# A change to a kernel

A Trainium2 kernel in raw Bass. Each change is traced through the code before it is run; then its result is given, and at the end why.

## The inputs

From the reference program:

~~~python
D_MODEL = 2048
BATCH = 1
SEQ = 256
DEPTH = 1
GRID_W = 64
CTX_LEN = 256
EPS = 1e-6
CONV_DIM = D_MODEL // 2
CONV_WIDTH = 31
SGU_DIM = D_MODEL // 2
SGU_CHUNK = 128
SGU_GROUPS = SGU_DIM // 128
NA_HEAD_DIM = 64
NA_HEADS = (D_MODEL // 2) // NA_HEAD_DIM
NA_DIM = NA_HEADS * NA_HEAD_DIM
NA_KH = 8
NA_KW = 16
N_BRANCH = 3
D_FF = 4 * D_MODEL
Q_OFF = 2 * CONV_DIM + 2 * SGU_DIM
K_OFF = Q_OFF + NA_DIM
V_OFF = K_OFF + NA_DIM
G_OFF = V_OFF + NA_DIM
IN_DIM = G_OFF + N_BRANCH * D_MODEL
NEG_INF = -1e30
DEPTH_2 = 2
CHUNK = 64
N_META = 16
Q_BLOCK = 128
N_MIXERS = 2
RMS_EPS = 1e-6
DA_HEADS = 8
DA_HEAD_DIM = D_MODEL // (2 * DA_HEADS)
DA_V_DIM = 2 * DA_HEAD_DIM
ROPE_THETA = 500000.0
ROPE_DIM = DA_HEAD_DIM // 4
POOL_WINDOWS = (2, 4, 8, 16)
POOL_GROUPS = len(POOL_WINDOWS)
POOL_GROUP_DIM = D_MODEL // POOL_GROUPS
N_ATTN_LAYERS = (DEPTH_2 + 1) // 2
N_POOL_LAYERS = DEPTH_2 // 2
_drawn_inputs = setup_inputs
def setup_inputs(seed=0):
    out = dict(first_inputs(seed))
    for name, value in second_inputs(seed + 1).items():
        if name != "x":
            out[name + "_2"] = value
    return out
def setup_inputs(seed=0):
    import zlib
    import numpy as np
    out = dict(_drawn_inputs(seed))
    spreads = {}
    factors = {'norm1_g': 2.981,
     'b_in': 7.701,
     'conv_b': 27.21,
     'conv_ln_g': 14.56,
     'conv_ln_b': 64.0,
     'sgu_ln_g': 6.454,
     'sgu_ln_b': 25.197,
     'sgu_b': 3.323,
     'na_rpb': 6.906,
     'b_o': 27.452,
     'b_ff1': 19.225,
     'b_ff2': 26.368,
     'attn_lambda_q1_2': 8.0,
     'norm2_g': 3.82}
    for name, (base, spread) in spreads.items():
        noise = np.random.default_rng([zlib.crc32(name.encode()), seed]).standard_normal(out[name].shape)
        drawn = base * np.exp(spread * noise) if base else spread * noise
        out[name] = jnp.asarray(drawn.astype(out[name].dtype))
    for name, factor in factors.items():
        out[name] = (out[name] * factor).astype(out[name].dtype)
    return out
~~~

## The kernel

This version passes the check below. Parts that the changes do not touch are left out, as marked.

~~~python
from contextlib import ExitStack
import numpy as np
import concourse.bass as bass
from concourse import mybir
F32 = mybir.dt.float32
F32R = mybir.dt.float32r
ALU = mybir.AluOpType
ACT = mybir.ActivationFunctionType
AX = mybir.AxisListType
D = 2048
T = 256
NM = 16
L = T + NM
LP = 288
KU = 8
NRAW = 4
NSPLIT = 5
AHEAD = 3
MOD0 = (0, 4, 1, 5, 2, 6, 3, 7)
WHOLE = (2, 5)
NEARLY, NLEAD = 48, 4
NSTART = 64 + NLEAD
# ... lines 23 to 29 stand in the diff
VECS = [("c", 16), ("cc", 16), ("b_mod", 96), ("n1g", 16), ("n2g", 16), ("b_in", 104), ("conv_b", 8),
        ("cln_g", 8), ("cln_b", 8), ("conv_w", 248), ("sln_g", 8), ("sln_b", 8), ("b_o", 16),
        ("b_ff1", 64), ("b_ff2", 16), ("fin_g", 16), ("pre_g", 32), ("post_g", 32), ("sub_g", 2),
        ("p_scale", 16), ("lam", 4)]
VOFF = {}
_at = 0
for _n, _w in VECS:
    VOFF[_n] = _at
    _at += _w
NVEC = _at
C_ID, C_MASK, C_COS, C_SIN, C_ONE, C_EPS = 0, 128, 192, 192 + L, 192 + 2 * L, 193 + 2 * L
NCONST = 194 + 2 * L
SC, HB, BQ, G1, G1C, G2M, LAMC, SG, PB, FP = 0, 32, 136, 144, 160, 176, 192, 196, 200, 216
SQ = dict(sgv=0, cv=8, n2=16, s=32, on=64, z=80, pin=96, z2=112)
ADD = dict(sgv_m=0, sgv=8, cv_m=16, cv=24, n2=32, s=48, on=80, z=96, pin=111, z2=127)
MEAN = dict(x=0, ctx=1, sgv_m=2, sgv=3, cv_m=4, cv=5, n2=6, s1=7, s2=8, on=9, z=17, pin=18, z2=19)
CHUNKS = {L: (0, 128, L - 128), T: (NM, L - 128)}
MCOL = 288
LAST = (5, 10, 14, 16)
ROW = dict(x=0, ctx=1, sgv_m=2, sgv=3, cv_m=4, cv=5, s1=6, on=7, z=15, z2=16)
SGU_TICKS, PIN_TICKS = 7, 6
def conv_steps(t):
    return t % 2 if 26 <= t < 42 + SGU_TICKS else 2 + t % 2
CONV_TICKS, _n = 0, 0
while _n < 248:
    _n += conv_steps(CONV_TICKS)
    CONV_TICKS += 1
GATES = (72, 88, 56)
class Count:
    def __init__(self, sem):
        self.sem, self.n = sem, 0
    def up(self):
        self.n += 1
        return self.sem, 1
class Bank:
    def __init__(self, ap):
        self.ap, self.free = ap, None
class Ticks:
    def __init__(self):
        self.active = []
    def spawn(self, task):
        self.active.append(task)
        return task
    def tick(self):
        for task in list(self.active):
            if next(task, Ticks) is Ticks:
                self.active.remove(task)
    def finish(self, *tasks):
        for task in tasks:
            while task in self.active:
                self.tick()
def unit_plan():
    plan = []
    def full(name, m, kh=2):
        for h in range(kh):
            plan.append((name, m, h))
    def lead(name, m, h0=0):
        for h in range(2):
            for j in range(4):
                plan.append((name, m + j, h0 + h))
    mod = [("mod", nb, q) for nb in MODS for q in range(8)]
    mod0 = [("mod0" if q in WHOLE else "mods", nb, q) for nb in MOD0 for q in range(8)]
    plan += mod0[:NEARLY]
    for j in range(NLEAD):
        plan.append(("w_in", 40 + j, 0))
        plan += mod0[NEARLY + 8 * j:NEARLY + 8 * j + 8]
    for j in range(NLEAD):
        plan.append(("w_in", 40 + j, 1))
    for m in list(range(40 + NLEAD, 56)) + list(range(32, 40)) + list(range(24, 32)):
        full("w_in", m)
    for m in range(8):
        full("w_in", m)
        full("w_in", 8 + m)
    for m in range(16, 24):
        full("w_in", m)
    for g0, name in ((72, "w_sgu"), (88, "w_na"), (56, "w_conv")):
        for m in range(16):
            full("w_in", g0 + m)
            full(name, m, 1)
    for m in range(16):
        full("w_o", m)
    for c in range(4):
        if c == 0:
            lead("w_ff1", 0)
        for m in range(4 if c == 0 else 0, 16):
            full("w_ff1", 16 * c + m)
        lead("w_ff2", 0, 2 * c)
        for m in range(4, 16):
            plan.append(("w_ff2", m, 2 * c))
            plan.append(("w_ff2", m, 2 * c + 1))
    kv, q, glu, sgu, ff1 = NSTART, *(plan.index(("w_in", m, 0)) for m in (32, 0, 56)), plan.index(("w_ff1", 0, 0))
    out = []
# ... lines 122 to 128 stand in the diff
    assert out.index(("mod", 15, 7)) < out.index(("w_o", 14, 0))
    plan = out
    for h in range(8):
        for m in (16 + 2 * h, 17 + 2 * h, 2 * h, 2 * h + 1, 32 + 2 * h, 33 + 2 * h, 48 + 2 * h, 49 + 2 * h):
            full("w_ain", m)
    lead("w_aout", 0)
    for m in range(4, 16):
        full("w_aout", m)
    lead("w_pin", 0)
    for m in range(4, 32):
        full("w_pin", m)
    for g in range(4):
        plan += [("w_grp", g, 0), ("w_grp", g, 1)]
    lead("w_pout", 0)
    for m in range(4, 16):
        full("w_pout", m)
    return plan
def early_times(plan, lead):
    places = [i for i in range(NSTART) if plan[i][0] != "mod0"]
    at, n = [], 0
    for i in range(NSTART):
        seen = sum(p <= i for p in places)
        upto = min(len(places), seen + lead)
        at.append(places[n:upto])
        n = max(n, upto)
    return at
def split_times(plan):
    act, dve, later = {FIRST - 1: []}, {FIRST - 1: []}, []
    place, use, done = NSTART, NSTART, set()
    n = sum(name != "mod" for name, _, _ in plan[NSTART:])
    def ahead(j, limit):
        nonlocal place
        while place < len(plan) and place <= limit:
            if plan[place][0] != "mod":
                act[j].append(place)
            later.append(place)
            place += 1
    ahead(FIRST - 1, use + AHEAD)
    dve[FIRST - 1] += later[:AHEAD - 1]
    done.update(later[:AHEAD - 1])
    del later[:AHEAD - 1]
    for j in range(FIRST, FIRST + n):
        act[j], dve[j] = [], []
        while plan[use][0] == "mod":
            use += 1
        near = sum(plan[i][0] == "mod" for i in range(use, min(use + AHEAD + 3, len(plan))))
        dve[j] += later
        later.clear()
        ahead(j, use + AHEAD + min(near, 2))
        done.update(dve[j])
        while use not in done:
            dve[j].append(later[0])
            done.add(later.pop(0))
        use += 1
    return act, dve
def build(nc, ar, out_d):
    ctx = ExitStack()
    with ctx:
        def sem(name):
            return ctx.enter_context(nc.semaphore(name))
        def sb(name, shape, dt=F32, stack=ctx, side="left"):
            return stack.enter_context(nc.sbuf_tensor(name, shape, dt, side=side))
        vec = sb("vec", [128, NVEC])
        cst = sb("cst", [128, NCONST])
        modv = sb("modv", [128, 128])
        vt = sb("vt", [128, 256])
        H = sb("H", [128, 16, L])
        sb("front", [128, 8])
        msum = sb("msum", [128, 120], F32, ctx, "right")
        over = ExitStack()
        extra, under, upon = [], [], []
        for i in range(2):
            under.append(sb(f"under{i}", [128, 12, T], F32, over))
            extra.append(sb(f"raw{NRAW + i}", [128, KU * 128], F32, over))
            sb(f"beside{i}", [128, 16 * (LP - T)], F32, over)
        over.close()
        AH, AL = sb("AH", [128, 16, LP], F32R), sb("AL", [128, 16, LP], F32R)
        pad = sb("pad", [128, 16])
        rt, spare = pad[:, 0:4], pad[:, 4:5]
        raws = [sb(f"raw{i}", [128, KU * 128]) for i in range(NRAW)]
# ... lines 209 to 212 left out
        sb("after", [128, 128])
# ... lines 214 to 341 left out
        raw_at, load_no, before, loads, last = [], [], [], [0] * (NRAW + NEXTRA), {}
# ... lines 343 to 365 left out
        def mod_ends(j):
            return [plan[i][1] for i in dve_at.get(j, ()) if plan[i][0] == "mod" and plan[i][2] == 7]
# ... lines 368 to 390 left out
            unit = FIRST - 1
            def units(n):
                nonlocal unit
                for _ in range(n):
                    unit += 1
                    for _ in dve_at[unit]:
                        block_in()
            e.dma_start(vec[:, :], ar["vec"]).then_inc(s_vec, 16)
            for _ in range(3):
                block_in()
            e.dma_start(cst[:, :], ar["cst"]).then_inc(s_cst, 16)
            block_in()
            e.dma_start(H[:, :, NM:L], ar["x"]).then_inc(s_x, 16)
            for _ in range(4):
                block_in()
            e.dma_start(ctxv, ar["ctx"]).then_inc(s_ctx, 16)
            for _ in range(NSTART + NRAW + len(dve_at[FIRST - 1]) - 8):
                block_in()
            units(32 - NLEAD)
            e.dma_start(H[:, :, 0:NM], ar["meta"]).then_inc(s_meta, 16)
            e.wait_ge(s_vtok, 8)
            for h in range(2):
                bias_in(h)
            for n in range(38):
                units(1)
                u = n - 3
                if 0 <= u < 32 and u % 2 and 1 <= u // 2 < 15:
                    h = u // 2 + 1
                    e.wait_ge(s_bias, 2 * (h - 2) + 2)
                    bias_in(h)
            units(26)
            e.wait_ge(s_na, 16)
            e.dma_start(WS, ar["sgu_w"]).then_inc(s_ws, 16)
            e.dma_start(BSr, ar["sgu_b"].partition_broadcast(128)).then_inc(s_bs, 16)
            units(len(place_of) - unit - 1)
            for n, (k0, k1) in enumerate(zip((0, *LAST), LAST)):
                e.wait_ge(s_fin, n + 1)
                e.dma_start(out_d[:, k0:k1, :], Z[:, k0:k1, 0:T]).then_inc(s_out, 16)
            e.wait_ge(s_out, 16 * len(LAST))
        @block.tensor
        def _(e):
            ticks = Ticks()
            spawn, tick, finish = ticks.spawn, ticks.tick, ticks.finish
            bank = [Bank(p) for p in acc]
            s0, s1, tb, xb = Bank(S0), Bank(S1), Bank(TB), Bank(XB)
            unit_at, tile_at = -1, 0
            def opened(b):
                if b.free is not None:
                    e.wait_ge(*b.free)
                return b
            def unit(b, k0, parts, start, stop, ready=None):
                nonlocal unit_at
                unit_at += 1
                j = unit_at
                for nb in mod_ends(j):
                    spawn(mod_turn(nb))
                hi, lo = his[j % NSPLIT], los[j % NSPLIT]
                e.wait_ge(s_hi, j + 1)
                for k in range(KU):
                    if ready is not None:
                        ready(k0 + k)
                    many = len(parts(0)) > 1
                    for i, (xh, xl, o) in enumerate(parts(k0 + k)):
                        e.matmul(b.ap[:, o], hi[:, k, :], xh, start=start and k + i == 0, stop=False,
                                 skip_group_check=many)
                        e.matmul(b.ap[:, o], hi[:, k, :], xl, start=False, stop=False, skip_group_check=many)
                        if k + i == 0:
                            e.wait_ge(s_lo, j + 1)
                        mm = e.matmul(b.ap[:, o], los[j % NSPLIT][:, k, :], xh, start=False,
                                      stop=stop and k == KU - 1, skip_group_check=many)
                mm.then_inc(s_unit, 1)
                tick()
            def gemm(parts, free, n=2, ready=None):
                nonlocal tile_at
                b = opened(bank[tile_at % 4])
                tile_at += 1
                for i in range(n):
                    unit(b, KU * i, parts, i == 0, i == n - 1, ready)
                b.free = free
            def units_together(bs, k0, parts, start, stop, ready):
# ... lines 471 to 476 stand in the diff
                    for i, b in enumerate(bs):
                        hi, lo = his[(j0 + i) % NSPLIT], los[(j0 + i) % NSPLIT]
                        if k == 0:
                            e.wait_ge(s_hi, j0 + i + 1)
                        e.matmul(b.ap[:, o], hi[:, k, :], xh, start=start and k == 0, stop=False)
                        e.matmul(b.ap[:, o], hi[:, k, :], xl, start=False, stop=False)
                        if k == 0:
                            e.wait_ge(s_lo, j0 + i + 1)
                        mm = e.matmul(b.ap[:, o], lo[:, k, :], xh, start=False, stop=stop and k == KU - 1)
                        if k == KU - 1:
                            mm.then_inc(s_unit, 1)
                for _ in bs:
                    tick()
            def gemm_lead(parts, frees, ready, out=None, joint=(0, 0)):
                nonlocal tile_at
                bs = [bank[(tile_at + i) % 4] for i in range(4)]
                tile_at += 4
                for i in range(2):
                    if joint[i]:
                        if i == 0:
                            for b in bs[:joint[i]]:
                                opened(b)
                        units_together(bs[:joint[i]], KU * i, parts, i == 0, i == 1, ready)
                    for m, b in enumerate(bs):
                        if m >= joint[i]:
                            if i == 0:
                                opened(b)
                            unit(b, KU * i, parts, i == 0, i == 1, ready)
                        if i == 1:
                            b.free = frees(m)
                            if out is not None:
                                spawn(out(m))
            def mean(key, n, total=ssum, last=None):
                opened(xb)
                e.wait_ge(s_add, last)
                e.matmul(XB[:, 0:n], ones[:, :], sumv(total, n), start=True, stop=True).then_inc(s_mean, 1)
                xb.free = (s_root, MEAN[key] + 1) if key != "s2" else (s_l1, 1)
            def turned_mean(key, n, last, i):
                opened(xb)
                e.wait_ge(s_add, last)
                for c, t in enumerate(CHUNKS[n]):
                    e.matmul(XB[:, MCOL + c:MCOL + c + 1], ssum[:, t:t + 128], ones[:, 0:1], start=(c == 0),
                             stop=False, skip_group_check=True)
                e.wait_ge(s_sq, i + 1)
                for c, t in enumerate(CHUNKS[n]):
                    t -= L - n
                    mm = e.matmul(XB[:, MCOL + c:MCOL + c + 1], sqr[i % 2][:, max(t, 0):max(t, 0) + 128],
                                  ones[:, 0:1], start=False, stop=True, skip_group_check=True)
                mm.then_inc(s_mean, 1)
            def turned_back(n, times, free):
                e.wait_ge(s_rt, times)
                c1 = 0
                for c, t in enumerate(CHUNKS[n]):
                    c0, c1 = c1, t + 128 - (L - n)
                    mm = e.matmul(XB[:, c0:c1], rt[:, c:c + 1].broadcast_to([128, 128]),
                                  ident[:, 128 - (c1 - c0):128], start=True, stop=True)
                mm.then_inc(s_rb, 1)
                xb.free = free
            e.wait_ge(s_setup, 1)
            e.matmul(XB[:, 0:2], ones[:, :], vt[:, LAMC:LAMC + 2], start=True, stop=True).then_inc(s_lamp, 1)
            xb.free = (s_lame, 1)
            lat = lambda k: [(A1H[:, k, :], A1L[:, k, :], slice(0, T))]
            both = lambda k: [(A1H[:, k, :], A1L[:, k, :], slice(0, T)), (CH[:, k, :], CL[:, k, :], slice(T, 2 * T))]
            def norms():
                for c, key in enumerate(("x", "ctx")):
                    for _ in range(6 - 3 * c):
                        yield
                    opened(xb)
                    for k in range(16):
                        if k % 4 == 0:
                            e.wait_ge(s_sqx, 4 * c + k // 4 + 1)
                        mm = e.matmul(XB[:, 0:T], ones[:, :], squares[4 * c + k // 4][:, k % 4, :],
                                      start=(k == 0), stop=(k == 15))
                    mm.then_inc(s_mean, 1)
                    xb.free = (s_root, MEAN[key] + 1)
                    yield
            def mod0_turn(r):
                yield
                if r < 7:
                    yield
# ... lines 557 to 568 left out
            for i in range(NSTART):
                name, nb, q = plan[i]
                if name == "w_in":
                    b = opened(bank[nb - 40])
# ... lines 573 to 575 left out
                r = MOD0.index(nb)
# ... lines 577 to 587 left out
                else:
                    unit_at += 1
                    u = unit_at
# ... lines 591 to 604 left out
            def mod_turn(nb):
                yield
                opened(xb)
                n = MODS.index(nb) + 1
                e.wait_ge(s_mod, 8 * n)
                for j in range(4):
                    mm = e.transpose(XB[:, 128 * j:128 * j + 128], macc[n % 2][:, 128 * j:128 * j + 128], ident)
                mm.then_inc(s_modt, 1)
                xb.free = (s_modv, n)
                yield
# ... lines 615 to 751 left out
            for c in range(4):
                if c == 0:
                    gemm_lead(shifted, lambda m: (s_fr, m + 1), h_ready)
                    for m in range(4, RAWS):
                        gemm(shifted, (s_fr, m + 1))
                for m in range(RAWS if c == 0 else 0, 16):
                    gemm(normal, (s_fr, 16 * c + m + 1),
                         ready=(lambda k: e.wait_ge(s_nl, k + 1)) if c == 0 and m == RAWS else None)
# ... lines 760 to 866 left out
            for g in range(4):
                for mp in range(2):
                    unit_at += 1
                    j = unit_at
# ... lines 871 to 894 left out
        def _(e):
# ... lines 896 to 898 left out
            unit_at, n_sq, n_root = FIRST - 1, 0, 0
# ... lines 900 to 909 left out
            def units(n, more=0):
                nonlocal unit_at
                for _ in range(n):
                    unit_at += 1
                    first_parts(unit_at)
# ... lines 915 to 954 left out
            def mod0_out(r, nb):
                if r < 7:
                    yield
                e.wait_ge(s_unit, unit_no["mods", nb, 7] + 1)
# ... lines 959 to 963 left out
                have.add(nb)
# ... lines 965 to 980 left out
            for i in range(NSTART):
                name, nb, q = plan[i]
                for p in act_early[i]:
                    first_part(p)
                if name != "w_in" and q == 7:
                    spawn(mod0_out(MOD0.index(nb), nb))
# ... lines 987 to 1130 left out
                e.wait_ge(s_vnt, m + 1)
                if m == 0:
                    e.wait_ge(s_na, 16)
                if m > 3:
                    e.wait_ge(s_sp, m - 3)
                e.activation(VQ[m % 4], TB[:, 0:T].rearrange("p (c q) -> p c q", c=2), ACT.Copy).then_inc(s_vq, 1)
                yield from gelu(8 + m, used["w_in", 16 + m, 0], m, col("b_in", 16 + m))
                yield
                e.wait_ge(s_sx, m + 1)
                e.activation(BH[:, m, :], tmp[3 + (8 + m) % 3][:, 0:T], ACT.Copy, scale=0.5).then_inc(s_bh, 1)
                yield
            for m in range(8):
                units(2)
                spawn(sgu_out(m))
            for _ in range(SGU_TICKS):
                tick()
            def gate_out(n, m):
                i = 16 * n + m
                e.wait_ge(s_unit, used["w_in", GATES[n] + m, 0])
                if i > 2:
                    e.wait_ge(s_br, i - 2)
                b = HB + GATES[n] + m
                e.activation(tg[i % 3][:, :], acc[2 * i % 4][:, 0:T], ACT.Tanh, scale=0.5,
                             bias=vt[:, b:b + 1]).then_inc(s_gate, 1)
                yield
            def mixed_out(m):
                yield
                e.wait_ge(s_mix, m + 1)
                if m == 0:
                    e.wait_ge(s_bl, 24)
                e.activation(Y1H[:, m, :], tmp[m % 3][:, 0:T], ACT.Copy, scale=0.5).then_inc(s_yh, 1)
                yield
            for n in range(3):
                if n == 1:
                    e.wait_ge(s_unit, used["w_sgu", 15, 0])
                    e.wait_ge(s_na, 16)
                    for k in range(8):
                        e.activation(BH[:, k, :], NA[:, k, :], ACT.Copy).then_inc(s_bh, 1)
                if n == 2:
                    finish(cv)
                    e.wait_ge(s_unit, used["w_na", 15, 0])
                    for k in range(8):
                        e.wait_ge(s_cy, k + 1)
                        e.activation(BH[:, k, :], CV[:, k, :], ACT.Copy, scale=0.5).then_inc(s_bh, 1)
                for m in range(16):
                    units(2)
                    spawn(gate_out(n, m))
                    units(1)
                    if n == 2:
                        spawn(mixed_out(m))
            for _ in range(3):
                tick()
            def wo_out(m):
                e.wait_ge(s_unit, used["w_o", m, 0])
                if m > 2:
                    e.wait_ge(s_h, m - 2)
                elif m == 0:
                    e.wait_ge(s_yl, 16)
                e.activation(tmp[m % 3][:, 0:T], acc[m % 4][:, 0:T], ACT.Identity, bias=col("b_o", m)).then_inc(s_wo, 1)
                yield
                e.wait_ge(s_h, m + 1)
                if m == 0:
                    e.wait_ge(s_sh, 1)
                    e.wait_ge(s_unit, used["w_conv", 15, 0])
                e.activation(AH[:, m, 0:T], H[:, m, NM:L], ACT.Identity, scale=vt[:, G2M + m:G2M + m + 1])
                square(H[:, m, NM:L], T)
                yield
                yield
            for m in range(16):
                units(2)
                spawn(wo_out(m))
            shift = modv[:, 48:64].unsqueeze(2).broadcast_to([128, 16, 2])
            e.wait_ge(s_modv, 12)
            e.activation(AH[:, :, T:T + 2], shift, ACT.Copy).then_inc(s_shl, 1)
            def n2():
                yield
                yield
                root(rown, T)
                yield
                for k in range(16):
# ... lines 1211 to 1217 stand in the diff
                i = 16 * c + m
                x = tmp[3 + i % 3]
                while n_root < MEAN["n2"] + 1:
                    yield
                yield
                e.wait_ge(s_fr, i + 1)
                e.activation(x[:, 0:T], x[:, 0:T], ACT.Square).then_inc(*own.up())
                e.wait_ge(own.sem, own.n)
                if m == 0:
                    e.wait_ge(s_unit, used["w_ff2", 15, c - 1] if c else used["w_o", 15, 0])
                e.activation(Y1H[:, m, :], x[:, 0:T], ACT.Copy).then_inc(s_fh, 1)
                yield
            def ff2_out(m):
                x = tmp[m % 3]
                e.wait_ge(s_unit, used["w_ff2", m, 3])
                if m > 2:
                    e.wait_ge(s_h, 16 + m - 2)
                e.activation(x[:, 0:T], acc[m % 4][:, 0:T], ACT.Identity, bias=col("b_ff2", m)).then_inc(s_fx, 1)
                yield
                yield
                e.wait_ge(s_h, 16 + m + 1)
                if m == 0:
                    e.wait_ge(s_unit, used["w_ff1", 63, 0])
                    e.wait_ge(s_setup, 3)
                e.activation(AH[:, m, NM:L], H[:, m, NM:L], ACT.Identity, scale=vt[:, FP + m:FP + m + 1])
                square(H[:, m, NM:L], T)
                square(H[:, m, NM:L], T, col("fin_g", m))
                yield
            def meta_tokens():
                mv, qv = (a[:, 0:T].rearrange("p (k t) -> p k t", k=16) for a in (tmp[6], macc[1]))
                e.wait_ge(s_meta, 16)
                e.wait_ge(s_modt, 16)
                e.activation(qv, H[:, :, 0:NM], ACT.Square).then_inc(s_m2, 1)
                yield
                e.wait_ge(s_m1, 1)
                e.wait_ge(s_unit, used["w_ff1", 63, 0])
                e.activation(AH[:, :, 0:NM], mv, ACT.Copy).then_inc(s_m4, 1)
                yield
            for c in range(4):
                if c == 0:
                    units(4)
                    for m in range(4):
                        units(1)
                        spawn(ff1_out(c, m))
                for m in range(4 if c == 0 else 0, 16):
                    units(2)
                    spawn(ff1_out(c, m))
                if c == 3:
                    spawn(meta_tokens())
                units(4)
                for m in range(4):
                    units(1)
                    if c == 3:
                        spawn(ff2_out(m))
                for m in range(4, 16):
                    units(2)
                    if c == 3:
                        spawn(ff2_out(m))
            def last_norm():
                nonlocal n_root
                for _ in range(3):
                    yield
                root(rows[ROW["s1"] % 2], T, (s_xc, 16))
                yield
                e.wait_ge(s_l1, 1)
                e.activation(rown[:, :], tmp[6][:, :], ACT.Sqrt, bias=eps).then_inc(s_root, 1)
                n_root += 1
                yield
            spawn(last_norm())
            def diff_head(h):
                vk = VK[h % 2]
                yield
                e.wait_ge(s_vkt, h + 1)
                if h > 1:
                    e.wait_ge(s_o, 2 * (h - 1))
                e.activation(vk[:, 1:3, :], TB[:, :].rearrange("p (j c) -> p j c", j=2), ACT.Copy)
                e.activation(vk[0:16, 0, :], XB[0:16, 0:256], ACT.Copy).then_inc(s_vk, 1)
                yield
                for i, (nq, nk) in enumerate(((128, L), (128, 144), (16, 16))):
                    t = 3 * h + i
# ... lines 1298 to 1374 left out
            unit_at += 1
            first_parts(unit_at)
            finish(*ticks.active)
            turned_root(L)
            unit_at += 1
            first_parts(unit_at)
# ... lines 1381 to 1411 left out
            for _ in range(2):
                unit_at += 1
                first_parts(unit_at)
# ... lines 1415 to 1435 left out
        def _(e):
# ... lines 1437 to 1439 left out
            unit_at, n_mod = FIRST - 1, 0
            def done():
                e.wait_ge(own.sem, own.n)
            def mod_out(nb):
                yield
                e.wait_ge(s_modt, MODS.index(nb) + 1)
                e.reduce_sum(msum[:, 0:4], XB[:, :].rearrange("p (j t) -> p j t", j=4), AX.X).then_inc(*own.up())
                done()
                e.tensor_tensor(modv[:, 4 * nb:4 * nb + 4], msum[:, 0:4], cols("b_mod", 4, 4 * nb),
# ... lines 1449 to 1455 left out
            def second_parts(j):
                nonlocal n_mod
                for i in dve_at[j]:
                    name, nb, q = plan[i]
                    raw = raws[raw_at[i]]
                    if name == "mod":
                        turn = MODS.index(nb) + 1
# ... lines 1463 to 1478 left out
                        if q == 7:
                            spawn(mod_out(nb))
                    else:
                        second_part(i)
            def units(n, more=0):
                nonlocal unit_at
                for _ in range(n):
                    unit_at += 1
                    second_parts(unit_at)
# ... lines 1488 to 1536 left out
            def mod0_out(nb):
# ... lines 1538 to 1540 left out
                e.wait_ge(s_m0t, MOD0.index(nb) + 1)
                e.tensor_tensor(modv[:, 4 * nb:4 * nb + 4], pv[:, 0, :], cols("b_mod", 4, 4 * nb), ALU.add)
                e.tensor_tensor(modv[:, 96 + 4 * nb:100 + 4 * nb], pv[:, 1, :], cols("b_mod", 4, 4 * nb),
                                ALU.add).then_inc(s_m0v, 1)
                have.add(nb)
# ... lines 1546 to 1581 left out
            for i in range(NSTART):
                name, nb, q = plan[i]
                for p in dve_early[i]:
                    second_part(p)
                if name != "w_in" and q == 7:
                    spawn(mod0_out(nb))
# ... lines 1588 to 1762 left out
            def branch_out(n, m, name):
                i = 16 * n + m
                b, g, x = acc[(2 * i + 1) % 4], tg[i % 3], tmp[m % 3]
                e.wait_ge(s_unit, used[name, m, 0])
                e.wait_ge(s_gate, i + 1)
                if n == 1 and m > 2:
                    e.wait_ge(s_madd, m - 2)
                if n == 2:
                    e.wait_ge(s_madd, 16)
                    if m > 2:
                        e.wait_ge(s_yl, m - 2)
                dst = M[:, m, :] if n == 0 else x[:, 0:T]
                e.scalar_tensor_tensor(out=dst, in0=g[:, :], scalar=1.0, in1=b[:, 0:T], op0=ALU.add,
                                       op1=ALU.mult).then_inc(s_br, 1)
                if n < 2:
                    return
                e.wait_ge(s_br, i + 1)
                e.tensor_tensor(x[:, 0:T], x[:, 0:T], M[:, m, :], ALU.add).then_inc(s_mix, 1)
                yield
                yield
                e.wait_ge(s_yh, m + 1)
                e.scalar_tensor_tensor(out=Y1L[:, m, :], in0=x[:, 0:T], scalar=0.5, in1=Y1H[:, m, :].bitcast(F32),
                                       op0=ALU.mult, op1=ALU.subtract).then_inc(s_yl, 1)
            for n, name in enumerate(("w_sgu", "w_na", "w_conv")):
                if n == 1:
                    e.wait_ge(s_unit, used["w_sgu", 15, 0])
                    for k in range(8):
                        e.wait_ge(s_bh, 8 + k + 1)
                        e.tensor_tensor(BL[:, k, :], NA[:, k, :], BH[:, k, :].bitcast(F32),
                                        ALU.subtract).then_inc(s_bl, 1)
                if n == 2:
                    finish(cv)
                    e.wait_ge(s_unit, used["w_na", 15, 0])
                    for k in range(8):
                        e.wait_ge(s_bh, 16 + k + 1)
                        e.scalar_tensor_tensor(out=BL[:, k, :], in0=CV[:, k, :], scalar=0.5,
                                               in1=BH[:, k, :].bitcast(F32), op0=ALU.mult,
                                               op1=ALU.subtract).then_inc(s_bl, 1)
                for m in range(16):
                    units(3)
                    spawn(branch_out(n, m, name))
            for _ in range(3):
                tick()
            def wo_out(m):
                yield
                e.wait_ge(s_wo, m + 1)
                e.wait_ge(s_modv, m // 4 + 1)
                e.scalar_tensor_tensor(out=H[:, m, NM:L], in0=tmp[m % 3][:, 0:T], scalar=modv[:, 32 + m:33 + m],
                                       in1=H[:, m, NM:L], op0=ALU.mult, op1=ALU.add).then_inc(s_h, 1)
                yield
                e.wait_ge(s_sq, SQ["n2"] + m + 1)
                e.scalar_tensor_tensor(out=AL[:, m, 0:T], in0=H[:, m, NM:L], scalar=vt[:, G2M + m:G2M + m + 1],
                                       in1=AH[:, m, 0:T].bitcast(F32), op0=ALU.mult,
                                       op1=ALU.subtract).then_inc(s_al, 1)
                yield
            e.wait_ge(s_modv, 8)
            e.scalar_tensor_tensor(out=vt[:, G2M:G2M + 16], in0=modv[:, 64:80], scalar=1.0, in1=cols("n2g", 16),
                                   op0=ALU.add, op1=ALU.mult).then_inc(s_sh, 1)
            for m in range(16):
                units(2)
                spawn(wo_out(m))
            shift = modv[:, 48:64].unsqueeze(2).broadcast_to([128, 16, 2])
            e.wait_ge(s_shl, 1)
            e.tensor_tensor(AL[:, :, T:T + 2], shift, AH[:, :, T:T + 2].bitcast(F32), ALU.subtract).then_inc(s_sh, 1)
            def n2():
                yield
                yield
                e.wait_ge(s_root, MEAN["n2"] + 1)
                e.reciprocal(rown[:, 0:T], rown[:, 0:T]).then_inc(*own.up())
                done()
                have.add("n2")
                yield
                def low(k):
                    e.wait_ge(s_nh, k + 1)
                    e.scalar_tensor_tensor(out=NL[:, k, :], in0=tmp[k % 3][:, 0:T], scalar=modv[:, 48 + k:49 + k],
                                           in1=NH[:, k, :].bitcast(F32), op0=ALU.add, op1=ALU.subtract).then_inc(s_nl, 1)
                for k in range(16):
                    if k > 2:
                        e.wait_ge(s_nl, k - 2)
                    e.scalar_tensor_tensor(out=tmp[k % 3][:, 0:T], in0=H[:, k, NM:L], scalar=vt[:, G2M + k:G2M + k + 1],
# ... lines 1843 to 1849 stand in the diff
                low(15)
            spawn(n2())
            def ff1_out(c, m):
                i = 16 * c + m
                b, x, sc = acc[m % 4], tmp[3 + i % 3], st4[i % 6]
                while "n2" not in have:
                    yield
                e.wait_ge(s_unit, used["w_ff1", i, 0])
                if i > 2:
                    e.wait_ge(s_fl, i - 2)
                if i < RAWS:
                    e.tensor_tensor(x[:, 0:T], b[:, 0:T], rown[:, 0:T], ALU.mult).then_inc(*own.up())
                    e.tensor_tensor(sc[:, 0:1], b[:, T:T + 1], col("b_ff1", i), ALU.add).then_inc(s_f1, 1)
                    done()
                    e.wait_ge(s_f1, i + 1)
                    e.tensor_scalar(x[:, 0:T], x[:, 0:T], sc[:, 0:1], 0.0, ALU.add, ALU.max).then_inc(s_fr, 1)
                else:
                    e.tensor_scalar(x[:, 0:T], b[:, 0:T], col("b_ff1", i), 0.0, ALU.add, ALU.max).then_inc(s_fr, 1)
                yield
                yield
                e.wait_ge(s_fh, i + 1)
                e.tensor_tensor(Y1L[:, m, :], x[:, 0:T], Y1H[:, m, :].bitcast(F32), ALU.subtract).then_inc(s_fl, 1)
            def ff2_out(c, m):
                b, g = acc[m % 4], modv[:, 80 + m:81 + m]
                if c == 3:
                    yield
                    e.wait_ge(s_fx, m + 1)
                else:
                    e.wait_ge(s_unit, used["w_ff2", m, c])
                    e.wait_ge(s_modv, 13 + m // 4)
                if c == 0:
                    e.wait_ge(s_al, m + 1)
                else:
                    e.wait_ge(s_f2, 16 * (c - 1) + m + 1)
                e.scalar_tensor_tensor(out=H[:, m, NM:L], in0=(tmp[m % 3] if c == 3 else b)[:, 0:T], scalar=g,
                                       in1=H[:, m, NM:L], op0=ALU.mult,
                                       op1=ALU.add).then_inc(s_h if c == 3 else s_f2, 1)
                yield
                if c < 3:
                    return
                yield
                e.wait_ge(s_sq, SQ["s"] + 2 * m + 2)
                e.scalar_tensor_tensor(out=AL[:, m, NM:L], in0=H[:, m, NM:L], scalar=vt[:, FP + m:FP + m + 1],
                                       in1=AH[:, m, NM:L].bitcast(F32), op0=ALU.mult,
                                       op1=ALU.subtract).then_inc(s_al, 1)
            def meta_tokens():
                mv, qv = (a[:, 0:T].rearrange("p (k t) -> p k t", k=16) for a in (tmp[6], macc[1]))
                e.wait_ge(s_meta, 16)
                e.tensor_tensor(mv, H[:, :, 0:NM], cols("pre_g", 16).unsqueeze(2).broadcast_to([128, 16, NM]),
                                ALU.mult).then_inc(s_m1, 1)
                yield
                e.wait_ge(s_m2, 1)
                e.reduce_sum(ssum2[:, 0:NM], qv.rearrange("p k t -> p t k"), AX.X).then_inc(s_m3, 1)
                yield
                e.wait_ge(s_m4, 1)
                e.tensor_tensor(AL[:, :, 0:NM], mv, AH[:, :, 0:NM].bitcast(F32), ALU.subtract).then_inc(s_m5, 1)
            for c in range(4):
                if c == 0:
                    units(4)
                for m in range(16):
                    units(1 if c == 0 and m < 4 else 2)
                    spawn(ff1_out(c, m))
                if c == 3:
                    spawn(meta_tokens())
                units(4)
                for m in range(16):
                    units(1 if m < 4 else 2)
                    spawn(ff2_out(c, m))
            def last_norm():
                s1, y = rows[ROW["s1"] % 2], tmp[6]
                for _ in range(3):
                    yield
                e.wait_ge(s_root, MEAN["s1"] + 1)
                e.reciprocal(s1[:, 0:T], s1[:, 0:T]).then_inc(*own.up())
                done()
                e.wait_ge(s_mean, MEAN["s2"] + 1)
                e.tensor_tensor(y[:, NM:L], XB[:, NM:L], s1[:, 0:T], ALU.mult).then_inc(*own.up())
                done()
                e.tensor_tensor(y[:, NM:L], y[:, NM:L], s1[:, 0:T], ALU.mult)
                e.tensor_copy(y[:, 0:NM], XB[:, 0:NM]).then_inc(s_l1, 1)
# ... lines 1930 to 2103 left out
            for _ in range(2):
                unit_at += 1
                second_parts(unit_at)
# ... lines 2107 to 2311 left out
~~~

## The check

Each version is built for the chip and then run in the instruction-level simulator with its race detector on. The run must end, and the outputs must be finite and agree with the reference within bounds. A version can fail by a data race, a semaphore race, a deadlock, NaN or inf, wrong values, a read of memory that it has not written, or a refusal by the build. The simulator fills memory that was never written with NaN and refuses most reads of bytes that still belong to an earlier tile. The race detector takes semaphore waits and drains, with what follows from them, as order. Queue order serves between TensorE's matmuls and transposes, except in the row-tile case below; on another engine it does not order a compute instruction's write after an earlier compute instruction's read, whatever the distance. It also counts as data races, when nothing orders them, two engines on one PSUM bank and 32-partition quadrant, reads included; two matmuls from different row tiles of one tiling mode into one bank and quadrant; and two Pool instructions in which different Q7 cores both read or both write the same 16 partitions, the cores being counted from each operand's start partition. A wait on an engine's compute instruction covers its earlier compute instructions. Most reads of SBUF or PSUM bytes last written under another tensor's name are refused, padding included.

## Change 1, to the kernel above

~~~diff
--- before.py
+++ after.py
@@ -23,7 +23,7 @@
 MODS = (8, 9, 10, 11, 16, 17, 18, 19, 12, 13, 14, 15, 20, 21, 22, 23)
 FIRST = 64 - 8 * len(WHOLE) + NLEAD
 NEXTRA = 5
-RAWS = 6
+RAWS = 8
 EPS = 1e-6
 SCALE2 = 128.0 ** -0.5
 NEG = -1e30
@@ -122,7 +122,7 @@
     for i, u in enumerate(plan):
         out.append(u)
         for _ in range(1 + i % 2 if kv <= i < q else i % 3 < 2 if q <= i < glu else
-                       i % 2 if sgu <= i < ff1 else i >= ff1 and i % 5 < 3):
+                       i % 2 if sgu <= i < ff1 else i >= ff1 + 2 * RAWS - 2 and i % 3 < 2):
             if mod:
                 out.append(mod.pop(0))
     assert not mod and out.index(("mod", 19, 7)) < out.index(("w_conv", 14, 0))
@@ -471,6 +471,9 @@
                 nonlocal unit_at
                 j0 = unit_at + 1
                 unit_at += len(bs)
+                for j in range(j0, unit_at + 1):
+                    for nb in mod_ends(j):
+                        spawn(mod_turn(nb))
                 for k in range(KU):
                     ready(k0 + k)
                     (xh, xl, o), = parts(k0 + k)
@@ -1211,7 +1214,7 @@
                     e.wait_ge(s_nx, k + 1)
                     e.activation(NH[:, k, :], tmp[k % 3][:, 0:T], ACT.Identity,
                                  bias=modv[:, 48 + k:49 + k]).then_inc(s_nh, 1)
-                    if k % 2:
+                    if k % 4:
                         yield
             spawn(n2())
             def ff1_out(c, m):
@@ -1843,7 +1846,7 @@
                                            in1=rown[:, 0:T], op0=ALU.mult, op1=ALU.mult).then_inc(s_nx, 1)
                     if k > 1:
                         low(k - 2)
-                    if k % 2:
+                    if k % 4:
                         yield
                 low(14)
                 yield
~~~

### Trace

1. Hunks in order.
- `RAWS` goes from 6 to 8: tiles 0..7 of `w_ff1` use `shifted` (AH/AL), `rown` and `st4[i % 6]`; the first `normal` tile is m = 8.
- The mod interleave in `unit_plan` starts at `ff1 + 14` with `i % 3 < 2`.
- `units_together` spawns `mod_turn` (XB, `s_modt`).
- Both `n2` tasks yield on `k % 4` (tmp[0..2], NH, NL, `s_nx`, `s_nh`, `s_nl`).

2. Are all mod units placed? Raw indices: kv = 68, q = 96, glu = 128, sgu = 272, ff1 = 352. Range 68..95 gives 42, 96..127 gives 22, and 272..351 gives 40, in all 104 of 128. The remaining 24 now follow i = 366, 367, 369, 370, ..., 399, 400. `assert not mod` holds. The other asserts concern placements before ff1, which are unchanged.

3. Are the gates ready? FF2 chunk 0 waits for `13 + m // 4`. Turn 13 is mod 104, placed after i = 351. Turns 14, 15 and 16 end after 376, 388 and 400. Tiles m = 4, 8 and 12 of `w_ff2` lie at 392, 400 and 408. Each turn starts at least eight units before its first use, and `mod_out` needs only a few ticks. The shift reads need `s_modv` 12, mod 96, placed before ff1.

4. Does `n2` finish issuing before the first normal tile? On VectorE, ticks 1 and 2 yield and tick 3 does the reciprocal. Tick 4 does k = 0, 1, tick 5 k = 2, tick 6 k = 3, tick 7 k = 4, 5. Twelve of the sixteen k yield, so k = 15 falls in tick 15, `low(14)` in tick 16 and `low(15)` in tick 17. Units before m = 8 number 4 + 4 + 8 = 16, so unit offset 16 carries tick 17. PE needs `s_nl` 8 there and 16 at offset 17. The old count was tick 13 against 12 units, the same margin. VectorE issues `low(15)` before `second_parts` of offset 17, so PE is not left waiting for something queued behind its own progress.

5. Do ACT and VectorE block each other in `n2`? Both have the same cadence. `low(k - 2)` waits `s_nh` k - 1, issued by ACT at an earlier or equal step. At k = 3, `s_nl` 1 comes from `low(0)`, issued at k = 2. Neither waits on later work.

6. `sc = st4[i % 6]`: i = 6 and 7 now rewrite st4[0] and st4[1]. Is the write ordered after `tensor_scalar` of i = 0 read it? `e.wait_ge(s_fl, i - 2)` gives 4 at i = 6, the fourth `Y1L` write, issued after that read; a wait covers earlier instructions. For i = 7 it gives 5, after i = 1. The new `sc` read follows `s_f1` i + 1. No race.

7. Raw operands live longer. AH is rewritten by ACT in FF2 only after `used["w_ff1", 63, 0]`; after `n2`, `rown` is next rewritten in `last_norm`. tmp[3..5] in `ff1_out` stay apart from tmp[0..2] in `n2`. Banks follow `(s_fr, m + 1)`: m = 8 opens bank 0 after `s_fr` 5. The definition of NH is not printed, but it was already written while raw tiles read AH.

8. Joint units: can the new spawn deadlock? In the chunk 0 FF2 lead (i = 384..391), turn 15 ends after i = 388. By `split_times`, i = 386 has limit use + 5, which takes that mod, so VectorE handles it at i = 387, the fourth lead unit. VectorE waits on `s_modt` at the tick of 388. If the first half were joint, its four ticks emit the transposes before 388. If the second half were joint over all four, PE would need lo of 391, queued behind that wait.

9. Is that second case possible? The FF2 call is not printed. In the old plan turn 16 followed i = 391 and fell in `dve_at` of 389, the second unit of the second half. The old `units_together` spawned nothing, so a joint second half covering 389 would have lost a turn and hung. The passing kernel therefore excludes it. The FF1 lead prints no joint argument, and later leads have no mods left.

10. Values: `shifted` tiles add `b[:, T:T + 1]` plus bias after scaling by `rown`, algebraically equal to the normal path for m = 6, 7.

11. No fault found. The riskiest new access is the rewrite of st4[0], closed by `e.wait_ge(s_fl, i - 2)`; the residual risk lies in unprinted mod and raw-slot bookkeeping. The forecast is a pass.

Verdict before the run: it passes the check (chance of passing: 83 in 100).

### Result

The version passed the check. It also gave the right result on a Trainium2 chip.

## Why change 1 passed

A near version deadlocked:

~~~text
DeadlockException: Deadlock detected!
simulate(): machine quiescent with 40 timeline(s) still parked — deadlock:
  core 0 I-1187: parked on SemWait { wait: SyncWait { sync_type: semaphore, id: 122, ant_name: Some("s_lo"), wait_mode: sem_ge_imm, wait_value: Some(398), wait_reg: None }, receive_overhead_ns: 0 }
  core 0 I-13490: parked on SemWait { wait: SyncWait { sync_type: semaphore, id: 124, ant_name: Some("s_mod"), wait_mode: sem_ge_imm, wait_value: Some(128), wait_reg: None }, receive_overhead_ns: 29 }
~~~

From that version to this one:

~~~diff
--- before.py
+++ after.py
@@ -123,5 +123,5 @@
         out.append(u)
         for _ in range(1 + i % 2 if kv <= i < q else i % 3 < 2 if q <= i < glu else
-                       i % 2 if sgu <= i < ff1 else i >= ff1 + 2 * RAWS - 2 and i % 2):
+                       i % 2 if sgu <= i < ff1 else i >= ff1 + 2 * RAWS - 2 and i % 3 < 2):
             if mod:
                 out.append(mod.pop(0))
~~~

The risky place is the late supply of modulation blocks. VectorE's `ff2_out(0, m)` runs `e.wait_ge(s_modv, 13 + m // 4)`, so m = 12 needs all 16 turns. The printed line `i >= ff1 + 2 * RAWS - 2 and i % 3 < 2` places the 24 remaining blocks after i = 366 to 400. Turn 16 therefore ends eight units before m = 12 starts at 408.

With `i % 2` they run from 367 to 413. VectorE reaches the `s_modv` 16 wait in the tick of 410, but would process the last block only at 411. By `split_times` it has then issued lo parts through 412, so `s_lo` stops at 397. On PE, `mod_turn` is spawned at 411 and waits for `s_mod` 128 in the tick of 412. That fits the parked `s_mod` 128. The `s_lo` 398 wait is likely a loader waiting for a raw slot. VectorE's own wait is not in the excerpt.

The rule comes from the code: queued work cannot pass a wait ahead of it. For the raised `RAWS`, `n2` issues `low(15)` in tick 17, before VectorE's next `second_parts`. The reuse of `st4[i % 6]` is held by `e.wait_ge(s_fl, i - 2)`.

The trace in hindsight. The forecast was right. Step 3 decided it: turn ends at 376, 388 and 400 against first uses at 392, 400 and 408, which recount correctly. It did not spell out the VectorE cycle that a later end would cause. Steps 2, 4 and 6 also recount: 104 blocks placed before ff1, tick 17 for `low(15)`, and `s_fl` 4 before `st4[0]` is rewritten. Step 9 rested on the left-out FF2 call, inferred from the passing kernel, and step 7 on the unprinted definition of NH. The pass settles both doubts for this schedule, along with the unprinted raw-slot bookkeeping named in step 11.

To carry over. When a change delays or thins blocks interleaved into an in-order plan, compute where each group's last block lands and check that the engine processes it before its own queue reaches the wait that needs that group.
